# A change to a kernel

A Trainium2 kernel in Tile for eight cores. Each change is traced through the code before it is run; then its result is given, and at the end why.

## The inputs

From the reference program:

~~~python
D_MODEL = 2048
BATCH = 1
SEQ = 512
DEPTH = 1
GRID_W = 64
ROPE_THETA = 10000.0
Q_BLOCK = 128
EPS = 1e-6
HEAD_DIM = 128
HA = 8
HKV = 2
G_A = HA // HKV
HB = 8
QK_NOPE = 128
QK_ROPE = 64
V_DIM = 128
KV_RANK = 512
QK_B = QK_NOPE + QK_ROPE
W_QA = HA * HEAD_DIM
W_KA = HKV * HEAD_DIM
W_VA = HKV * HEAD_DIM
W_QB = HB * QK_B
W_CKV = KV_RANK
W_KPE = QK_ROPE
W_IN = W_QA + W_KA + W_VA + W_QB + W_CKV + W_KPE
MIX_A = HA * HEAD_DIM
MIX_B = HB * V_DIM
MIX_W = MIX_A + MIX_B
D_FF = 4 * D_MODEL
N_MOD = 6
kernel_name = "hybrid_gqa_mla_axialrope_block"
_drawn_inputs = setup_float32
def setup_float32(seed: int = 0) -> dict:
    key = jax.random.key(0)
    ks = jax.random.split(key, 20)
    f = jnp.float32
    def w(k, shape, fan_in):
        return jax.random.normal(k, shape, f) * (fan_in ** -0.5)
    def gain(k, shape):
        return 1.0 + 0.05 * jax.random.normal(k, shape, f)
    L = DEPTH
    return {
        "x": jax.random.normal(ks[0], (BATCH, SEQ, D_MODEL), f),
        "c": jax.random.normal(ks[1], (BATCH, D_MODEL), f),
        "w_ada": w(ks[2], (L, D_MODEL, N_MOD * D_MODEL), D_MODEL),
        "b_ada": 0.02 * jax.random.normal(ks[3], (L, N_MOD * D_MODEL), f),
        "g_pre_attn": gain(ks[4], (L, D_MODEL)),
        "w_in": w(ks[5], (L, D_MODEL, W_IN), D_MODEL),
        "g_q_a": gain(ks[6], (L, HEAD_DIM)),
        "g_k_a": gain(ks[7], (L, HEAD_DIM)),
        "g_ckv": gain(ks[8], (L, KV_RANK)),
        "w_kv_b": w(ks[9], (L, KV_RANK, HB * (QK_NOPE + V_DIM)), KV_RANK),
        "g_out_a": gain(ks[10], (L, MIX_A)),
        "g_out_b": gain(ks[11], (L, MIX_B)),
        "w_out": w(ks[12], (L, MIX_W, D_MODEL), MIX_W),
        "g_post_attn": gain(ks[13], (L, D_MODEL)),
        "g_pre_mlp": gain(ks[14], (L, D_MODEL)),
        "w_mlp_in": w(ks[15], (L, D_MODEL, D_FF), D_MODEL),
        "w_mlp_out": w(ks[16], (L, D_FF, D_MODEL), D_FF),
        "g_post_mlp": gain(ks[17], (L, D_MODEL)),
    }
def setup_float32(seed=0):
    import zlib
    import numpy as np
    out = dict(_drawn_inputs(seed))
    spreads = {}
    factors = {'g_pre_attn': 7.518,
     'g_q_a': 8.0,
     'g_k_a': 8.0,
     'g_ckv': 3.505,
     'g_out_a': 3.224,
     'g_out_b': 3.352}
    for name, (base, spread) in spreads.items():
        noise = np.random.default_rng([zlib.crc32(name.encode()), seed]).standard_normal(out[name].shape)
        drawn = base * np.exp(spread * noise) if base else spread * noise
        out[name] = __import__('jax').numpy.asarray(drawn.astype(out[name].dtype))
    for name, factor in factors.items():
        out[name] = (out[name] * factor).astype(out[name].dtype)
    return out
def setup_inputs():
    return {k: jnp.asarray(v).astype(jnp.bfloat16) for k, v in setup_float32(0).items()}
~~~

## The kernel

This version passes the check below.

~~~python
import numpy as np
import ml_dtypes
import concourse.bass as bass
from concourse import mybir
BF = mybir.dt.bfloat16
F32 = mybir.dt.float32
ALU = mybir.AluOpType
ACT = mybir.ActivationFunctionType
AX = mybir.AxisListType
RG = [list(range(8))]
ALL = ("core_a", "core_b", "hbm")
EPS = 1e-6
def input_shard_spec():
    return {
        "w_kv_b": (None, None, ALL),
        "w_mlp_in": (None, None, ALL),
        "w_mlp_out": (None, ALL, None),
    }
def _rope_np(dim):
    t = np.arange(512)
    row, col = (t // 64).astype(np.float32), (t % 64).astype(np.float32)
    half = dim // 2
    inv = np.float32(10000.0) ** (-np.arange(0, half, 2, dtype=np.float32) / np.float32(half))
    ar, ac = row[:, None] * inv, col[:, None] * inv
    ang = np.concatenate([ar, ar, ac, ac], axis=-1).astype(np.float32)
    def lay(a):
        return a.reshape(4, 128, dim).transpose(1, 0, 2).reshape(128, 4 * dim)
    return lay(np.cos(ang)).astype(np.float32), lay(np.sin(ang)).astype(np.float32)
def kernel(tc, ins, outs):
    nc = tc.nc
    V, S, G, T = nc.vector, nc.scalar, nc.gpsimd, nc.tensor
    out = outs[0]
    def gate(later, *earlier, sync=True):
        kind = mybir.DependencyClass.Sync if sync else mybir.DependencyClass.NoSync
        for e in earlier:
            tc.add_manual_dep(later.ins, e.ins.name, mybir.DependencyInfo(kind, mybir.DependencyReason.DATA), reason="pace")
    p = np.arange(128)
    ident = np.eye(128, dtype=np.float32)
    selY = np.zeros((128, 2, 32), np.float32)
    for t in range(2):
        for i in range(16):
            selY[np.arange(8) * 16 + i, t, t * 16 + i] = 1
    selX = np.zeros((8, 128, 2, 32), np.float32)
    for k in range(8):
        for t in range(2):
            for i in range(16):
                selX[k, 16 * k + i, t, 16 * t + i] = 1
    cb = np.concatenate([ident, selY.reshape(128, -1)], 1).astype(ml_dtypes.bfloat16)
    hh = (p[:, None] % 32 == p[None, :] % 32).astype(np.float32)
    cosA, sinA = _rope_np(128)
    cosB, sinB = _rope_np(64)
    cf = np.concatenate([np.full((128, 1), 1 / 16, np.float32), hh], 1).astype(np.float32)
    ctab = np.concatenate([cosA, sinA, cosB, sinB], 1).astype(np.float32)
    d_cb = nc.inline_tensor(cb, name="c_bf")
    d_cf = nc.inline_tensor(cf, name="c_f32")
    d_tab = nc.inline_tensor(ctab, name="c_tab")
    d_sx = nc.inline_tensor(selX.reshape(1024, 64).astype(ml_dtypes.bfloat16), name="c_selx")
    pid = nc.sync.partition_id()
    pidg = nc.gpsimd.partition_id()
    import contextlib
    es = contextlib.ExitStack()
    with es:
        sb = es.enter_context(tc.sbuf_pool(name="sb", bufs=1))
        ovp = es.enter_context(tc.sbuf_pool(name="ov", bufs=1))
        psp = es.enter_context(tc.psum_pool(name="ps", bufs=1))
        K = 1024
        def ov(shape, dt, name, kb):
            return ovp.tile(shape, dt, name=name, tag=name, offset=int(kb * K))
        def st(shape, dt=BF, name=None, tag=None, bufs=1):
            return sb.tile(shape, dt, name=name, tag=tag or name, bufs=bufs)
        def ps(name, shape, dt=F32, tag="acc"):
            return psp.tile(shape, dt, name=name, tag=tag, bufs={"acc": 4, "tp": 2, "sm": 2}[tag])
        def xchg(pairs, stream, **kw):
            with tc.collective(replica_groups=RG, shared_outs=[o[:] for o, _ in pairs], sems=len(pairs), stream=stream) as cc:
                incs = [cc.remote_dma_broadcast_einops(o[:], i, remote_sem=s, **kw) for (o, i), s in zip(pairs, cc.sems)]
                trig = list(cc.triggers)
                for (o, _), s, n in zip(pairs, cc.sems, incs):
                    cc.wait_inc(s, n, acquire=[o[:]])
            return trig
        nc.scalar.preload_act_table_set("natural_log_exp_and_others")
        ET = mybir.EngineType
        es.enter_context(tc.manual_schedule(engines={ET.PE, ET.Activation, ET.DVE, ET.Pool}))
        DS = nc.sync.dma_start
        ct = st([128, 16], BF, "ct")
        DS(out=ct[:], in_=ins["c"][0, :].rearrange("(p j) -> p j", j=16))
        consb = st([128, 192], BF, "consb")
        DS(out=consb[:, 0:128], in_=d_cb[:, 0:128])
        x = ov([128, 4, 2048], BF, "x", 0)
        xin = ins["x"][0].rearrange("(t p) d -> p t d", p=128)
        DS(out=x[:, 0, :], in_=xin[:, 0, :])
        consf = st([128, 129], F32, "consf")
        wa = ins["w_ada"][0].rearrange("(p j) n -> p j n", j=16)
        ada1 = [ov([128, 4, 512], BF, f"ada1_{k}", 64 + 4 * k) for k in range(4)]
        bsl = st([128, 6], BF, "bsl")
        ba = ins["b_ada"][0]
        for k in range(4):
            DS(out=ada1[k][:, :, 0:256], in_=wa[:, 4 * k:4 * k + 4, bass.ds(pid * 256, 256)])
            DS(out=ada1[k][:, :, 256:512], in_=wa[:, 4 * k:4 * k + 4, bass.ds(pid * 256 + 2048, 256)])
            if k == 0:
                DS(out=consf[:, 0:1], in_=d_cf[:, 0:1])
                DS(out=bsl[:, 0:2], in_=ba[bass.ds(pid * 256, 256)].rearrange("(j p) -> p j", p=128))
                DS(out=bsl[:, 2:4], in_=ba[bass.ds(pid * 256 + 2048, 256)].rearrange("(j p) -> p j", p=128))
                DS(out=bsl[:, 4:6], in_=ins["g_pre_attn"][0, bass.ds(pid * 256, 256)].rearrange("(j p) -> p j", p=128))
        for t in range(1, 4):
            DS(out=x[:, t, :], in_=xin[:, t, :])
        eps = st([128, 1], F32, "eps")
        V.memset(eps[:], EPS)
        ones = st([128, 128], BF, "ones")
        V.memset(ones[:], 1.0)
        identb = consb[:, 0:128]
        selYb = consb[:, 128:192].rearrange("p (t m) -> p t m", t=2)
        hhf = consf[:, 1:129]
        s16 = consf[:, 0:1]
        def rstd(o, ss, n, w):
            tmp = st([128, w], F32, "rstdtmp%d" % w, bufs=2)
            S.activation(tmp[:], ss, ACT.Ln, bias=eps[:, 0:1], scale=1.0 / n)
            S.activation(o, tmp[:], ACT.Exp, scale=-0.5)
        ca = st([128, 16], F32, "ca")
        ce = st([128, 16], F32, "ce")
        V.tensor_scalar(ce[:], ct[:], -1.0, 80.0, ALU.mult, ALU.min)
        S.activation(ce[:], ce[:], ACT.Exp)
        V.tensor_scalar(ce[:], ce[:], 1.0, None, ALU.add)
        V.reciprocal(ce[:], ce[:])
        V.tensor_tensor(ca[:], ce[:], ct[:], ALU.mult)
        chi = st([128, 16], BF, "chi")
        clo = st([128, 16], BF, "clo")
        V.tensor_copy(chi[:], ca[:])
        V.tensor_tensor(clo[:], ca[:], chi[:], ALU.subtract)
        crep = st([128, 16, 32], BF, "crep")
        V.tensor_copy(crep[:, :, 0:16], chi[:].unsqueeze(2).broadcast_to([128, 16, 16]))
        V.tensor_copy(crep[:, :, 16:32], clo[:].unsqueeze(2).broadcast_to([128, 16, 16]))
        def matvec(tiles, name):
            acc = ps("mv_" + name, [128, 512], tag="sm")
            for k in range(4):
                for q in range(4):
                    T.matmul(acc[32 * q:32 * q + 32, :], lhsT=crep[:, 4 * k + q, :], rhs=tiles[k][:, q, :],
                             start=(k == 0), stop=(k == 3))
            rows = ov([128, 512], F32, "mvrows" + name, 36 if name == "a" else 29)
            V.tensor_copy(rows[:], acc[:])
            return rows
        n_ev = [0]
        def evac(o, i, scale=None, e=None):
            n_ev[0] += 1
            if e == "S" or (e is None and n_ev[0] % 2):
                if scale is None:
                    return S.copy(o, i)
                return S.activation(o, i, ACT.Copy, scale=scale)
            if scale is None:
                return V.tensor_copy(o, i)
            return V.tensor_scalar(o, i, scale, None, ALU.mult)
        xT = ov([128, 16, 512], BF, "xT", 16)
        ssx = st([128, 4], F32, "ssx")
        rx = st([128, 4], F32, "rx")
        junkx = ov([128, 2048], BF, "junkx", 32)
        junk = st([128, 512], BF, "junk")
        def xsq(t):
            S.activation(junkx[:], x[:, t, :], ACT.Square, accum_out=ssx[:, t:t + 1])
        def xtr(t, gs, e):
            for g in gs:
                tp = ps("xtp", [128, 4, 128], BF, tag="acc")
                for c in range(4):
                    T.transpose(tp[:, c, :], x[:, t, (4 * g + c) * 128:(4 * g + c + 1) * 128], identb)
                evac(xT[:, 4 * g:4 * g + 4, 128 * t:128 * t + 128], tp[:], e=e[g % len(e)])
        xsq(0)
        xtr(0, range(4), "V")
        rows = matvec(ada1, "a")
        mps = ps("mps", [128, 4], tag="sm")
        for k in range(4):
            mpsw = T.matmul(mps[:, k:k + 1], lhsT=rows[:, 128 * k:128 * k + 128], rhs=s16, start=True, stop=True)
        modp = st([128, 4], F32, "modp")
        V.tensor_tensor(modp[:], mps[:], bsl[:, 0:4], ALU.add)
        modw = V.scalar_tensor_tensor(modp[:, 2:4], modp[:, 2:4], 1.0, bsl[:, 4:6], ALU.add, ALU.mult)
        modall = st([128, 8, 4], F32, "modall")
        xchg([(modall, modp[:])], None, repeat="R p f -> S p R f")
        xsq(1)
        xtr(1, range(4), "SV")
        xtr(2, range(4), "SV")
        xtr(3, range(4), "SV")
        shbf = st([128, 16], BF, "shbf")
        V.tensor_copy(shbf[:].rearrange("p (r j) -> p r j", j=2), modall[:, :, 0:2])
        shrep = [shbf[:, c:c + 1].broadcast_to([128, 128]) for c in range(16)]
        W = ov([128, 16, 520], BF, "W", 96)
        wi = ins["w_in"][0].rearrange("(c p) n -> p c n", p=128)
        for k in range(2):
            cs = slice(8 * k, 8 * k + 8)
            for d in (DS(out=W[:, cs, 0:64], in_=wi[:, cs, bass.ds(pid * 64 + 1024, 64)]),
                      DS(out=W[:, cs, 64:128], in_=wi[:, cs, bass.ds(pid * 64 + 3072, 64)]),
                      DS(out=W[:, cs, 128:136], in_=wi[:, cs, bass.ds(pid * 8 + 3584, 8)])):
                gate(d, mpsw)
        gqk = st([128, 2, 128], BF, "gqk")
        DS(out=gqk[:, 0, :], in_=ins["g_q_a"][0, :].partition_broadcast(128))
        DS(out=gqk[:, 1, :], in_=ins["g_k_a"][0, :].partition_broadcast(128))
        selX_ = st([128, 2, 32], BF, "selX")
        DS(out=selX_[:].rearrange("p a b -> p (a b)"), in_=d_sx[bass.ds(pid * 128, 128), :])
        tab = ov([128, 1536], F32, "tab", 112.5)
        DS(out=tab[:], in_=d_tab[:, :])
        DS(out=W[:, :, 136:264], in_=wi[:, :, bass.ds(pid * 128, 128)])
        DS(out=W[:, :, 264:520], in_=wi[:, :, bass.ds(pid * 192 + 1536, 256)])
        gcol = st([128, 2], BF, "gcol")
        DS(out=gcol[:, 0:1], in_=ins["g_out_a"][0, bass.ds(pid * 128, 128)].unsqueeze(1))
        DS(out=gcol[:, 1:2], in_=ins["g_out_b"][0, bass.ds(pid * 128, 128)].unsqueeze(1))
        gckv = st([128, 4], BF, "gckv")
        DS(out=gckv[:], in_=ins["g_ckv"][0].rearrange("(j p) -> p j", p=128))
        gcolf = st([128, 2], F32, "gcolf")
        gckvf = st([128, 4], F32, "gckvf")
        for c in range(16):
            evac(xT[:, c, :], xT[:, c, :], modall[:, c // 2, 2 + c % 2:3 + c % 2], e="V")
        xsq(2)
        xsq(3)
        rstd(rx[:], ssx[:], 2048, 4)
        t_cA = tab[:, 0:512].rearrange("p (t d) -> p t d", t=4)
        t_sA = tab[:, 512:1024].rearrange("p (t d) -> p t d", t=4)
        t_cB = tab[:, 1024:1280].rearrange("p (t d) -> p t d", t=4)
        t_sB = tab[:, 1280:1536].rearrange("p (t d) -> p t d", t=4)
        gtab = [ov([128, 4, 128], F32, f"gtab{k}", 118.5 + 2 * k) for k in range(4)]
        for k in range(2):
            gb = gqk[:, k, :].unsqueeze(1).broadcast_to([128, 4, 128])
            V.tensor_tensor(gtab[2 * k][:], t_cA, gb, ALU.mult)
            V.tensor_tensor(gtab[2 * k + 1][:], t_sA, gb, ALU.mult)
        psS = [ps(f"psS{t}", [128, 136]) for t in range(4)]
        bps = ps("bps", [128, 136], tag="sm")
        for c in range(16):
            T.matmul(bps[:], lhsT=shrep[c], rhs=W[:, c, 0:136], start=(c == 0), stop=(c == 15))
            for t in range(4):
                T.matmul(psS[t][:], lhsT=xT[:, c, 128 * t:128 * t + 128], rhs=W[:, c, 0:136], start=(c == 0), stop=(c == 15))
        bias = st([128, 456], F32, "bias")
        S.copy(bias[:, 0:136], bps[:])
        kvs = st([128, 4, 136], BF, "kvs")
        for t in range(4):
            kvw = V.scalar_tensor_tensor(kvs[:, t, :], psS[t][:], rx[:, t:t + 1], bias[:, 0:136], ALU.mult, ALU.add)
        kvg = ov([128, 8, 4, 136], BF, "kvg", 134.5)
        kvtrig = xchg([(kvg, kvs[:])], None, repeat="R p t f -> S p R t f")
        def proj(c0, c1, nm, tag):
            bp = ps("b" + nm, [128, c1 - c0], tag="sm")
            for c in range(16):
                T.matmul(bp[:], lhsT=shrep[c], rhs=W[:, c, c0:c1], start=(c == 0), stop=(c == 15))
            S.copy(bias[:, c0:c1], bp[:])
            def run(t):
                acc = ps("p" + nm, [128, c1 - c0], tag=tag)
                for c in range(16):
                    T.matmul(acc[:], lhsT=xT[:, c, 128 * t:128 * t + 128], rhs=W[:, c, c0:c1], start=(c == 0), stop=(c == 15))
                return acc
            return run
        big = []
        def bulk(first=None, **kw):
            d = DS(**kw)
            if first is not None:
                gate(d, first)
            if len(big) >= 3:
                gate(d, big[-3])
            big.append(d)
            return d
        wkv = st([128, 4, 256], BF, "wkv")
        bulk(first=kvtrig[0], out=wkv[:], in_=ins["w_kv_b"][0].rearrange("(c p) n -> p c n", p=128))
        wo = ov([128, 2, 2048], BF, "wo", 126.5)
        for h in range(2):
            bulk(first=kvtrig[0], out=wo[:, h, :], in_=ins["w_out"][0, bass.ds(pid * 128 + 1024 * h, 128), :])
        ada2 = []
        for gcp in range(2):
            tiles = [ov([128, 4, 512], BF, f"ada2_{gcp}_{k}", 64 + 16 * gcp + 4 * k) for k in range(4)]
            for k in range(4):
                for mm in range(2):
                    off = 2048 * (2 + 2 * gcp + mm)
                    bulk(out=tiles[k][:, :, 256 * mm:256 * mm + 256], in_=wa[:, 4 * k:4 * k + 4, bass.ds(pid * 256 + off, 256)])
            ada2.append(tiles)
        bcol = st([128, 4, 2], BF, "bcol")
        gcol3 = st([128, 3, 2], BF, "gcol3")
        for k, m in enumerate((2, 3, 4, 5)):
            gate(DS(out=bcol[:, k, :], in_=ba[bass.ds(pid * 256 + 2048 * m, 256)].rearrange("(j p) -> p j", p=128)), big[-4])
        for k, nm in enumerate(("g_post_attn", "g_pre_mlp", "g_post_mlp")):
            gate(DS(out=gcol3[:, k, :], in_=ins[nm][0, bass.ds(pid * 256, 256)].rearrange("(j p) -> p j", p=128)), big[-4])
        gate(DS(out=consb[:, 128:192], in_=d_cb[:, 128:192]), big[-4])
        gate(DS(out=consf[:, 1:129], in_=d_cf[:, 1:129]), big[-4])
        W1 = [ov([128, 8, 1024], BF, "W1a", 32), ov([128, 8, 1024], BF, "W1b", 48)]
        w1in = ins["w_mlp_in"][0].rearrange("(c p) n -> p c n", p=128)
        for c in range(8):
            bulk(out=W1[c // 4][:, 2 * (c % 4):2 * (c % 4) + 2, :], in_=w1in[:, 2 * c:2 * c + 2, :])
        def rope(o, src, ctab_, stab_, D, E, nm, rs=None):
            a = st([128, 4, D], F32, "ropeA%d" % D, bufs=1)
            b = st([128, 4, D], F32, "ropeB%d" % D, bufs=1)
            if rs is None:
                E.tensor_tensor(a[:], src, ctab_, ALU.mult)
                E.tensor_tensor(b[:], src, stab_, ALU.mult)
            else:
                for t in range(4):
                    E.scalar_tensor_tensor(a[:, t, :], src[:, t, :], rs[:, t:t + 1], ctab_[:, t, :], ALU.mult, ALU.mult)
                    E.scalar_tensor_tensor(b[:, t, :], src[:, t, :], rs[:, t:t + 1], stab_[:, t, :], ALU.mult, ALU.mult)
            f = D // 4
            av = a[:].rearrange("p t (h w f) -> p (t h) w f", w=2, f=f)
            bv = b[:].rearrange("p t (h w f) -> p (t h) w f", w=2, f=f)
            oview = o.rearrange("p t (h w f) -> p (t h) w f", w=2, f=f)
            E.tensor_tensor(oview[:, :, 0, :], av[:, :, 0, :], bv[:, :, 1, :], ALU.subtract)
            E.tensor_tensor(oview[:, :, 1, :], av[:, :, 1, :], bv[:, :, 0, :], ALU.add)
        def tpose4(dst, src, D, e):
            tp = ps("tp4", [128, 512], BF, tag="tp")
            for t in range(4):
                T.transpose(tp[0:D, 128 * t:128 * t + 128], src(t), identb)
            evac(dst, tp[0:D, :], e=e)
        qaf = ov([128, 4, 128], F32, "qaf", 144)
        qproj = proj(136, 264, "qa", "acc")
        for t in range(4):
            acc = qproj(t)
            V.scalar_tensor_tensor(qaf[:, t, :], acc[:], rx[:, t:t + 1], bias[:, 136:264], ALU.mult, ALU.add)
        xown = st([128, 2, 512], BF, "xown")
        def xownf(hf, e):
            gp = ps("xo", [128, 512], tag="sm")
            for t in range(2):
                for q in range(4):
                    T.matmul(gp[32 * q:32 * q + 32, :], lhsT=selX_[:, t, :], rhs=x[:, 2 * hf + t, 512 * q:512 * q + 512], start=(t == 0), stop=(t == 1))
            evac(xown[:, hf, :], gp[:], e=e)
        ssq = st([128, 4], F32, "ssq")
        rq = st([128, 4], F32, "rq")
        for t in range(4):
            S.activation(junk[:, 0:128], qaf[:, t, :], ACT.Square, accum_out=ssq[:, t:t + 1])
        rstd(rq[:], ssq[:], 128, 4)
        scA = st([128, 4], F32, "scA")
        nscA = st([128, 4], F32, "nscA")
        S.activation(scA[:], rq[:], ACT.Copy, scale=128 ** -0.5)
        S.activation(nscA[:], rq[:], ACT.Copy, scale=-(128 ** -0.5))
        qar = st([128, 4, 128], BF, "qar")
        rope(qar[:], qaf[:], gtab[0][:], gtab[1][:], 128, V, "qa")
        qn = st([128, 4, 128], BF, "qn")
        qpf = ov([128, 4, 64], F32, "qpf", 146)
        qprojb = proj(264, 456, "qb", "sm")
        def qbp(t):
            acc = qprojb(t)
            V.scalar_tensor_tensor(qn[:, t, :], acc[:, 0:128], rx[:, t:t + 1], bias[:, 264:392], ALU.mult, ALU.add)
            V.scalar_tensor_tensor(qpf[:, t, :], acc[:, 128:192], rx[:, t:t + 1], bias[:, 392:456], ALU.mult, ALU.add)
        qbp(0)
        ckT = ov([128, 4, 512], BF, "ckT", 151)
        def ckt(c, e):
            tp = ps("tpc", [128, 512], BF, tag="tp")
            for t in range(4):
                for o in range(2):
                    T.transpose(tp[64 * o:64 * o + 64, 128 * t:128 * t + 128], kvg[:, 2 * c + o, t, 64:128], identb)
            evac(ckT[:, c, :], tp[:], gckvf[:, c:c + 1], e=e)
        ssc = st([128, 4], F32, "ssc")
        rc = st([128, 4], F32, "rc")
        def sscf(t):
            S.activation(junk[:, 0:512].rearrange("p (r c) -> p r c", r=8), kvg[:, :, t, 64:128], ACT.Square, accum_out=ssc[:, t:t + 1])
        grp = (pidg // 4) * 2
        kaf = ov([128, 4, 128], F32, "kaf", 149)
        va = st([128, 4, 128], BF, "va")
        kpf = st([128, 4, 64], F32, "kpf")
        G.tensor_copy(kaf[:].rearrange("p t (r c) -> p r t c", r=2), kvg[:, bass.ds(grp, 2), :, 0:64])
        G.tensor_copy(kpf[:].rearrange("p t (r c) -> p r t c", r=8), kvg[:, :, :, 128:136])
        G.tensor_copy(va[:].rearrange("p t (r c) -> p r t c", r=2), kvg[:, bass.ds(grp + 4, 2), :, 0:64])
        G.tensor_copy(gckvf[:], gckv[:])
        kpr = st([128, 4, 64], BF, "kpr")
        rope(kpr[:], kpf[:], t_cB, t_sB, 64, G, "kp")
        ssk = st([128, 4], F32, "ssk")
        rk = st([128, 4], F32, "rk")
        for t in range(4):
            S.activation(junk[:, 0:128], kaf[:, t, :], ACT.Square, accum_out=ssk[:, t:t + 1])
        rstd(rk[:], ssk[:], 128, 4)
        kar = st([128, 4, 128], BF, "kar")
        ckt(0, "V")
        sscf(0)
        ckt(1, "S")
        qbp(1)
        rope(kar[:], kaf[:], gtab[2][:], gtab[3][:], 128, V, "ka", rk)
        sscf(1)
        sscf(2)
        ckt(2, "V")
        ckt(3, "S")
        sscf(3)
        rstd(rc[:], ssc[:], 512, 4)
        qaT = st([128, 512], BF, "qaT")
        kaT = st([128, 512], BF, "kaT")
        tpose4(qaT[:], lambda t: qar[:, t, :], 128, "V")
        xownf(0, "S")
        xownf(1, "S")
        tpose4(kaT[:], lambda t: kar[:, t, :], 128, "V")
        G.tensor_copy(gcolf[:], gcol[:])
        kvb = st([128, 4, 256], BF, "kvb")
        def kvmm(t, e):
            acc = ps("kvps", [128, 256], tag="sm")
            for c in range(4):
                T.matmul(acc[:], lhsT=ckT[:, c, 128 * t:128 * t + 128], rhs=wkv[:, c, :], start=(c == 0), stop=(c == 3))
            evac(kvb[:, t, :], acc[:], rc[:, t:t + 1], e=e)
        kpT = st([64, 512], BF, "kpT")
        knT = st([128, 512], BF, "knT")
        qnT = st([128, 512], BF, "qnT")
        qpT = st([64, 512], BF, "qpT")
        qpr = st([128, 4, 64], BF, "qpr")
        grows = ov([128, 4, 512], BF, "grows", 96)
        msend = st([128, 4, 2], F32, "msend")
        mgat = st([128, 8, 4, 2], F32, "mgat")
        mgb = st([128, 8, 4, 2], BF, "mgb")
        def gates_col(gcp, rows):
            mp = ps("mp", [128, 4], tag="tp")
            for k in range(4):
                T.matmul(mp[:, k:k + 1], lhsT=rows[:, 128 * k:128 * k + 128], rhs=s16, start=True, stop=True)
            V.tensor_tensor(msend[:, 2 * gcp:2 * gcp + 2, :].rearrange("p a b -> p (a b)"), mp[:], bcol[:, 2 * gcp:2 * gcp + 2, :].rearrange("p a b -> p (a b)"), ALU.add)
        def gates_send():
            V.tensor_tensor(msend[:, 0, :], msend[:, 0, :], gcol3[:, 0, :], ALU.mult)
            V.scalar_tensor_tensor(msend[:, 2, :], msend[:, 2, :], 1.0, gcol3[:, 1, :], ALU.add, ALU.mult)
            V.tensor_tensor(msend[:, 3, :], msend[:, 3, :], gcol3[:, 2, :], ALU.mult)
            xchg([(mgat, msend[:])], None, repeat="R p a b -> S p R a b")
        def gates_bc(m):
            if m == 0:
                V.tensor_copy(mgb[:], mgat[:])
            gp = ps("gp", [128, 512], tag="sm")
            for j in range(4):
                for q in range(4):
                    T.matmul(gp[32 * q:32 * q + 32, 128 * j:128 * j + 128], lhsT=mgb[:, 2 * q + j // 2, m, j % 2:j % 2 + 1].broadcast_to([128, 32]),
                             rhs=identb, start=True, stop=True)
            evac(grows[:, m, :], gp[:])
        scB = 192 ** -0.5
        rls = st([128, 2, 4], F32, "rls")
        Ps, PTs, oTs, zrs = {}, {}, {}, {}
        def score(u):
            h, t = u // 4, u % 4
            qs = slice(128 * t, 128 * t + 128)
            s_ps = ps("s_ps", [128, 512])
            if h == 0:
                T.matmul(s_ps[:], lhsT=qaT[:, qs], rhs=kaT[:], start=True, stop=True)
            else:
                T.matmul(s_ps[:], lhsT=qnT[:, qs], rhs=knT[:], start=True, stop=False)
                T.matmul(s_ps[:], lhsT=qpT[:, qs], rhs=kpT[:], start=False, stop=True)
            mx = st([128, 1], F32, "mx", bufs=4)
            V.reduce_max(mx[:], s_ps[:], axis=AX.X)
            nm = st([128, 1], F32, "nm", bufs=4)
            V.tensor_scalar(nm[:], mx[:], nscA[:, t:t + 1] if h == 0 else -scB, None, ALU.mult)
            P = st([128, 512], BF, "P", bufs=4)
            ls = st([128, 1], F32, "ls", bufs=8)
            S.activation(P[:], s_ps[:], ACT.Exp, bias=nm[:, 0:1], scale=scA[:, t:t + 1] if h == 0 else scB, accum_out=ls[:, 0:1])
            Ps[u] = (P, ls)
        def trans(u, e):
            h, t = u // 4, u % 4
            P, ls = Ps[u]
            if t % 2 == 0:
                PTs[u // 2] = st([128, 4, 256], BF, "PT", bufs=2)
            tp = ps("tpp", [128, 4, 128], BF, tag="tp")
            for c in range(4):
                T.transpose(tp[:, c, :], P[:, 128 * c:128 * c + 128], identb)
            evac(PTs[u // 2][:, :, 128 * (t % 2):128 * (t % 2) + 128], tp[:], e=e)
            V.reciprocal(rls[:, h, t:t + 1], ls[:])
        def pv(g):
            h = g // 2
            o_ps = ps("o_ps", [128, 256], tag="sm")
            for c in range(4):
                T.matmul(o_ps[:], lhsT=va[:, c, :] if h == 0 else kvb[:, c, 128:256], rhs=PTs[g][:, c, :], start=(c == 0), stop=(c == 3))
            oT = st([128, 256], BF, "oT", bufs=3)
            sq = st([128, 256], BF, "sq", bufs=3)
            V.tensor_scalar(oT[:], o_ps[:], gcolf[:, h:h + 1], None, ALU.mult)
            S.activation(sq[:], o_ps[:], ACT.Square)
            zs = [ov([128, 2050], BF, f"zs{g}{tt}", (0, 0, 8.125, 80.5)[g] + 4.0625 * tt) for tt in range(2)]
            oTs[g] = (oT, sq, zs)
        def zproj(g, tt, tag="acc"):
            h = g // 2
            oT, sq, zs = oTs[g]
            t = 2 * (g % 2) + tt
            r = rls[:, h, t:t + 1]
            sp = ps("ssp", [128, 1], tag="tp")
            T.matmul(sp[:], lhsT=sq[:, 128 * tt:128 * tt + 128], rhs=ones[:, 0:1], start=True, stop=True)
            V.tensor_scalar(zs[tt][:, 2048:2049], sp[:], r, r, ALU.mult, ALU.mult)
            V.tensor_copy(zs[tt][:, 2049:2050], ones[:, 0:1])
            for n in range(4):
                acc = ps("zacc", [128, 512], tag=tag)
                T.matmul(acc[:], lhsT=oT[:, 128 * tt:128 * tt + 128], rhs=wo[:, h, 512 * n:512 * n + 512], start=True, stop=True)
                evac(zs[tt][:, 512 * n:512 * n + 512], acc[:], r)
        ZR = [[16.25, 20.375, 24.5, 104], [64, 68.125, 72.25, 76.375]]
        def zsend(hf):
            pairs = []
            for h in range(2):
                zs = oTs[2 * h + hf][2]
                zr = [ov([128, 2050], BF, f"zr{h}{hf}{tt}", ZR[hf][2 * h + tt]) for tt in range(2)]
                pairs += [(zr[tt], zs[tt][:]) for tt in range(2)]
                zrs[2 * h + hf] = zr
            xchg(pairs, "z", rearrange="R (S i) c -> S (R i) c")
        def row_ss(src):
            ss = st([128, 1], F32, "rr", bufs=2)
            S.activation(junk[:], src, ACT.Square, accum_out=ss[:])
            hp = ps("hp", [128, 1], tag="tp")
            T.matmul(hp[:], lhsT=hhf, rhs=ss[:], start=True, stop=True)
            return hp
        def rstdb(o, ss, b):
            tmp = st([128, 1], F32, "rstdtmp1", bufs=2)
            S.activation(tmp[:], ss, ACT.Ln, bias=b[:, 0:1], scale=1.0 / 2048)
            S.activation(o, tmp[:], ACT.Exp, scale=-0.5)
        x1s, h2g = {}, {}
        htrig = []
        def post(hf):
            ssz = ps("ssz", [128, 2], tag="tp")
            psz = []
            for h in range(2):
                zr = zrs[2 * h + hf]
                pz = ps(f"pz{h}", [128, 512], tag="sm")
                for tt in range(2):
                    for q in range(4):
                        T.matmul(pz[32 * q:32 * q + 32, :], lhsT=selYb[:, tt, :], rhs=zr[tt][:, 512 * q:512 * q + 512], start=(tt == 0), stop=(tt == 1))
                for tt in range(2):
                    for q in range(4):
                        T.matmul(ssz[32 * q:32 * q + 32, h:h + 1], lhsT=selYb[:, tt, :], rhs=zr[tt][:, 2048:2049], start=(tt == 0), stop=(tt == 1))
                psz.append(pz)
            za = ov([128, 512], F32, f"za{hf}", 89 + 2 * hf)
            S.copy(za[:], psz[0][:])
            lab = st([128, 2], F32, "lab", bufs=2)
            S.activation(lab[:], ssz[:], ACT.Ln, bias=eps[:, 0:1], scale=1.0 / 1024)
            ebias = st([128, 1], F32, "ebias", bufs=2)
            V.tensor_scalar(ebias[:], ssz[:, 1:2], EPS / 1024, EPS * EPS, ALU.mult, ALU.add)
            rat = st([128, 1], F32, "rat", bufs=2)
            V.tensor_tensor(rat[:], lab[:, 1:2], lab[:, 0:1], ALU.subtract)
            S.activation(rat[:], rat[:], ACT.Exp, scale=0.5)
            zt = ov([128, 512], F32, f"zt{hf}", 155)
            V.scalar_tensor_tensor(zt[:], za[:], rat[:, 0:1], psz[1][:], ALU.mult, ALU.add)
            yield
            rz = st([128, 1], F32, "rz", bufs=2)
            hp = row_ss(zt[:])
            V.tensor_tensor(zt[:], zt[:], grows[:, 0, :], ALU.mult)
            rstdb(rz[:], hp[:], ebias)
            x1 = ov([128, 512], F32, f"x1_{hf}", 151 + 2 * hf)
            V.scalar_tensor_tensor(x1[:], zt[:], rz[:, 0:1], xown[:, hf, :], ALU.mult, ALU.add)
            x1s[hf] = x1
            yield
            r2 = st([128, 1], F32, "r2", bufs=2)
            hp = row_ss(x1[:])
            V.tensor_tensor(zt[:], x1[:], grows[:, 2, :], ALU.mult)
            rstdb(r2[:], hp[:], eps)
            h2 = st([128, 512], BF, "h2", bufs=1)
            V.scalar_tensor_tensor(h2[:], zt[:], r2[:, 0:1], grows[:, 1, :], ALU.mult, ALU.add)
            yield
            tp = ps("h2tp", [128, 4, 128], BF, tag="tp")
            for j in range(4):
                T.transpose(tp[:, j, :], h2[:, 128 * j:128 * j + 128], identb)
            hs = st([128, 4, 128], BF, "h2s", bufs=2)
            S.copy(hs[:, 0:2, :], tp[:, 0:2, :])
            V.tensor_copy(hs[:, 2:4, :], tp[:, 2:4, :])
            hg = ov([128, 8, 4, 128], BF, f"h2g{hf}", (112.5, 134.5)[hf])
            htrig.extend(xchg([(hg, hs[:])], "h", repeat="R p j f -> S p R j f"))
            h2g[hf] = hg
        uT = ov([128, 8, 512], BF, "uT", 142.5)
        def mlp1(hf, m):
            acc = ps("uacc", [128, 256])
            for q in range(4):
                for j in range(4):
                    kc = 4 * q + j
                    T.matmul(acc[:].rearrange("p (r f) -> p r f", r=8), lhsT=W1[kc // 8][:, kc % 8, 128 * m:128 * m + 128],
                             rhs=h2g[hf][:, :, j, 32 * q:32 * q + 32], start=(kc == 0), stop=(kc == 15))
            ur = st([128, 256], BF, "ur", bufs=2)
            S.activation(ur[:].rearrange("p (t r i) -> p r t i", t=2, r=8), acc[:].rearrange("p (r t i) -> p r t i", r=8, t=2), ACT.Relu)
            V.tensor_tensor(uT[:, m, 256 * hf:256 * hf + 256], ur[:], ur[:], ALU.mult)
        yrs, ypss = {}, {}
        def mlp2(hf, n):
            ys = ov([128, 2, 512], BF, f"ys{hf}{n}", 64 + 2 * n + 8 * hf)
            yr = ov([128, 2, 512], BF, f"yr{hf}{n}", 80 + 2 * n + 8 * hf)
            for tt in range(2):
                t = 2 * hf + tt
                acc = ps("yacc", [128, 512])
                for m in range(8):
                    T.matmul(acc[:], lhsT=uT[:, m, 128 * t:128 * t + 128], rhs=W2[m // 4][:, m % 4, 512 * n:512 * n + 512], start=(m == 0), stop=(m == 7))
                evac(ys[:, tt, :], acc[:])
            xchg([(yr, ys[:])], "y", rearrange="R (S i) t c -> S (R i) t c")
            yrs[hf, n] = yr
        def ysum(hf, n):
            if hf not in ypss:
                ypss[hf] = ps(f"Y{hf}", [128, 512], tag="sm")
            for tt in range(2):
                T.matmul(ypss[hf][32 * n:32 * n + 32, :], lhsT=selYb[:, tt, :], rhs=yrs[hf, n][:, tt, :], start=(tt == 0), stop=(tt == 1))
        def final(hf, yps):
            ry = st([128, 1], F32, "ry", bufs=2)
            hp = row_ss(yps[:])
            of = ov([128, 512], F32, f"of{hf}", 104 + 2 * hf)
            V.tensor_tensor(of[:], yps[:], grows[:, 3, :], ALU.mult)
            rstdb(ry[:], hp[:], eps)
            ob = ov([128, 512], BF, f"ob{hf}", 108 + hf)
            V.scalar_tensor_tensor(ob[:], of[:], ry[:, 0:1], x1s[hf][:], ALU.mult, ALU.add)
            og = ov([128, 8, 512], BF, f"og{hf}", (112.5, 134.5)[hf])
            xchg([(og, ob[:])], "o", repeat="R p f -> S p R f")
            for q in range(4):
                for tt in range(2):
                    r0 = 256 * hf + 128 * tt
                    eng = (nc.sync, nc.scalar)[tt] if hf else nc.sync
                    eng.dma_start(out=out[0, r0:r0 + 128, 512 * q:512 * q + 512].rearrange("(r i) c -> i r c", i=16),
                                  in_=og[32 * q + 16 * tt:32 * q + 16 * tt + 16, :, :])
        for u in range(4):
            score(u)
        kvmm(0, "V")
        kvmm(1, "S")
        qbp(2)
        kvmm(2, "V")
        kvmm(3, "S")
        trans(0, "V")
        qbp(3)
        rope(qpr[:], qpf[:], t_cB, t_sB, 64, G, "qp")
        trans(1, "S")
        tpose4(kpT[:], lambda t: kpr[:, t, :], 64, "V")
        tpose4(knT[:], lambda t: kvb[:, t, 0:128], 128, "S")
        pv(0)
        trans(2, "V")
        tpose4(qnT[:], lambda t: qn[:, t, :], 128, "S")
        rows0 = matvec(ada2[0], "b0")
        trans(3, "S")
        tpose4(qpT[:], lambda t: qpr[:, t, :], 64, "V")
        score(4)
        score(5)
        score(6)
        score(7)
        pv(1)
        rows1 = matvec(ada2[1], "b1")
        gates_col(0, rows0)
        trans(4, "S")
        gates_col(1, rows1)
        gates_send()
        trans(5, "V")
        pv(2)
        zproj(0, 0)
        trans(6, "S")
        zproj(0, 1)
        trans(7, "V")
        zproj(2, 0)
        zproj(2, 1)
        zsend(0)
        pv(3)
        gates_bc(0)
        zproj(1, 0)
        gates_bc(1)
        gates_bc(2)
        zproj(1, 1)
        p0, p1 = post(0), post(1)
        for _ in range(4):
            next(p0, None)
        zproj(3, 0)
        zproj(3, 1)
        zsend(1)
        W2 = [ov([128, 4, 2048], BF, f"W2_{k}", 16 * k) for k in range(2)]
        w2in = ins["w_mlp_out"][0].rearrange("(c p) n -> p c n", p=128)
        for k in range(2):
            for m in range(4):
                bulk(first=htrig[0] if k == 0 and m < 3 else None, out=W2[k][:, m, :], in_=w2in[:, 4 * k + m, :])
        gates_bc(3)
        for m in range(8):
            mlp1(0, m)
            if 2 <= m <= 5:
                next(p1, None)
        for m in range(8):
            mlp1(1, m)
        mlp2(0, 0)
        mlp2(0, 1)
        for n in range(2, 4):
            mlp2(0, n)
            ysum(0, n - 2)
        mlp2(1, 0)
        ysum(0, 2)
        mlp2(1, 1)
        ysum(0, 3)
        final(0, ypss[0])
        for n in range(2, 4):
            mlp2(1, n)
            ysum(1, n - 2)
        ysum(1, 2)
        ysum(1, 3)
        final(1, ypss[1])
~~~

## The check

Each version is built for the chip and then run in the instruction-level simulator with its race detector on. The run must end, and the outputs must be finite and agree with the reference within bounds. A version can fail by a data race, a semaphore race, a deadlock, NaN or inf, wrong values, a read of memory that it has not written, or a refusal by the build. The simulator fills memory that was never written with NaN and refuses most reads of bytes that still belong to an earlier tile. Tile gives a tile its slot at its first write; tiles of one tag take their slots in the order in which the code first writes them, while other ready work may be reordered; a deadlock over slots is found when the kernel is built. The race detector takes semaphore waits and drains, with what follows from them, as order. Queue order serves between TensorE's matmuls and transposes, except in the row-tile case below; on another engine it does not order a compute instruction's write after an earlier compute instruction's read, whatever the distance. It also counts as data races, when nothing orders them, two engines on one PSUM bank and 32-partition quadrant, reads included; two matmuls from different row tiles of one tiling mode into one bank and quadrant; and two Pool instructions in which different Q7 cores both read or both write the same 16 partitions, the cores being counted from each operand's start partition. A wait on an engine's compute instruction covers its earlier compute instructions. Most reads of SBUF or PSUM bytes last written under another tensor's name are refused, padding included.

## Change 1, to the kernel above

~~~diff
--- before.py
+++ after.py
@@ -126,6 +126,9 @@
         clo = st([128, 16], BF, "clo")
         V.tensor_copy(chi[:], ca[:])
         V.tensor_tensor(clo[:], ca[:], chi[:], ALU.subtract)
+        chl = st([128, 16, 2], BF, "chl")
+        V.tensor_copy(chl[:, :, 0], chi[:])
+        V.tensor_copy(chl[:, :, 1], clo[:])
         crep = st([128, 16, 32], BF, "crep")
         V.tensor_copy(crep[:, :, 0:16], chi[:].unsqueeze(2).broadcast_to([128, 16, 16]))
         V.tensor_copy(crep[:, :, 16:32], clo[:].unsqueeze(2).broadcast_to([128, 16, 16]))
@@ -163,12 +166,15 @@
                 evac(xT[:, 4 * g:4 * g + 4, 128 * t:128 * t + 128], tp[:], e=e[g % len(e)])
         xsq(0)
         xtr(0, range(4), "V")
-        rows = matvec(ada1, "a")
-        mps = ps("mps", [128, 4], tag="sm")
+        mps = ps("mps", [128, 4, 2], tag="sm")
         for k in range(4):
-            mpsw = T.matmul(mps[:, k:k + 1], lhsT=rows[:, 128 * k:128 * k + 128], rhs=s16, start=True, stop=True)
+            for q in range(4):
+                for b in range(4):
+                    mpsw = T.matmul(mps[:, b, :], lhsT=ada1[k][:, q, 128 * b:128 * b + 128], rhs=chl[:, 4 * k + q, :],
+                                    start=(k + q == 0), stop=(k == 3 and q == 3))
         modp = st([128, 4], F32, "modp")
-        V.tensor_tensor(modp[:], mps[:], bsl[:, 0:4], ALU.add)
+        V.tensor_tensor(modp[:], mps[:, :, 0], bsl[:, 0:4], ALU.add)
+        V.tensor_tensor(modp[:], modp[:], mps[:, :, 1], ALU.add)
         modw = V.scalar_tensor_tensor(modp[:, 2:4], modp[:, 2:4], 1.0, bsl[:, 4:6], ALU.add, ALU.mult)
         modall = st([128, 8, 4], F32, "modall")
         xchg([(modall, modp[:])], None, repeat="R p f -> S p R f")
@@ -354,27 +360,24 @@
             S.activation(junk[:, 0:128], kaf[:, t, :], ACT.Square, accum_out=ssk[:, t:t + 1])
         rstd(rk[:], ssk[:], 128, 4)
         kar = st([128, 4, 128], BF, "kar")
-        ckt(0, "V")
+        ckt(0, "S")
         sscf(0)
+        rope(kar[:], kaf[:], gtab[2][:], gtab[3][:], 128, V, "ka", rk)
         ckt(1, "S")
-        qbp(1)
-        rope(kar[:], kaf[:], gtab[2][:], gtab[3][:], 128, V, "ka", rk)
-        sscf(1)
-        sscf(2)
-        ckt(2, "V")
-        ckt(3, "S")
-        sscf(3)
-        rstd(rc[:], ssc[:], 512, 4)
         qaT = st([128, 512], BF, "qaT")
         kaT = st([128, 512], BF, "kaT")
         tpose4(qaT[:], lambda t: qar[:, t, :], 128, "V")
-        xownf(0, "S")
-        xownf(1, "S")
+        qbp(1)
+        sscf(1)
+        sscf(2)
+        ckt(2, "S")
         tpose4(kaT[:], lambda t: kar[:, t, :], 128, "V")
+        sscf(3)
+        rstd(rc[:], ssc[:], 512, 4)
         G.tensor_copy(gcolf[:], gcol[:])
         kvb = st([128, 4, 256], BF, "kvb")
         def kvmm(t, e):
-            acc = ps("kvps", [128, 256], tag="sm")
+            acc = ps("kvps", [128, 256], tag=("sm", "tp")[t % 2])
             for c in range(4):
                 T.matmul(acc[:], lhsT=ckT[:, c, 128 * t:128 * t + 128], rhs=wkv[:, c, :], start=(c == 0), stop=(c == 3))
             evac(kvb[:, t, :], acc[:], rc[:, t:t + 1], e=e)
@@ -550,74 +553,87 @@
                 acc = ps("yacc", [128, 512])
                 for m in range(8):
                     T.matmul(acc[:], lhsT=uT[:, m, 128 * t:128 * t + 128], rhs=W2[m // 4][:, m % 4, 512 * n:512 * n + 512], start=(m == 0), stop=(m == 7))
-                evac(ys[:, tt, :], acc[:])
+                if hf == 1 and n == 3:
+                    S.copy(ys[:, tt, 0:256], acc[:, 0:256])
+                    V.tensor_copy(ys[:, tt, 256:512], acc[:, 256:512])
+                else:
+                    evac(ys[:, tt, :], acc[:])
             xchg([(yr, ys[:])], "y", rearrange="R (S i) t c -> S (R i) t c")
             yrs[hf, n] = yr
-        def ysum(hf, n):
+        def ysum(hf, ns):
             if hf not in ypss:
                 ypss[hf] = ps(f"Y{hf}", [128, 512], tag="sm")
             for tt in range(2):
-                T.matmul(ypss[hf][32 * n:32 * n + 32, :], lhsT=selYb[:, tt, :], rhs=yrs[hf, n][:, tt, :], start=(tt == 0), stop=(tt == 1))
+                for n in ns:
+                    T.matmul(ypss[hf][32 * n:32 * n + 32, :], lhsT=selYb[:, tt, :], rhs=yrs[hf, n][:, tt, :], start=(tt == 0), stop=(tt == 1))
         def final(hf, yps):
             ry = st([128, 1], F32, "ry", bufs=2)
             hp = row_ss(yps[:])
             of = ov([128, 512], F32, f"of{hf}", 104 + 2 * hf)
             V.tensor_tensor(of[:], yps[:], grows[:, 3, :], ALU.mult)
             rstdb(ry[:], hp[:], eps)
-            ob = ov([128, 512], BF, f"ob{hf}", 108 + hf)
-            V.scalar_tensor_tensor(ob[:], of[:], ry[:, 0:1], x1s[hf][:], ALU.mult, ALU.add)
-            og = ov([128, 8, 512], BF, f"og{hf}", (112.5, 134.5)[hf])
-            xchg([(og, ob[:])], "o", repeat="R p f -> S p R f")
-            for q in range(4):
-                for tt in range(2):
-                    r0 = 256 * hf + 128 * tt
-                    eng = (nc.sync, nc.scalar)[tt] if hf else nc.sync
-                    eng.dma_start(out=out[0, r0:r0 + 128, 512 * q:512 * q + 512].rearrange("(r i) c -> i r c", i=16),
-                                  in_=og[32 * q + 16 * tt:32 * q + 16 * tt + 16, :, :])
+            r0 = 256 * hf
+            pairs = []
+            for e in range(2):
+                sl = slice(256 * e, 256 * e + 256)
+                ob = ov([128, 256], BF, f"ob{hf}{e}", 108 + hf + 0.5 * e)
+                V.scalar_tensor_tensor(ob[:], of[:, sl], ry[:, 0:1], x1s[hf][:, sl], ALU.mult, ALU.add)
+                og = ov([128, 8, 256], BF, f"og{hf}{e}", (112.5, 134.5)[hf] + 4 * e)
+                pairs.append((og, ob[:]))
+            xchg(pairs, "o", repeat="R p f -> S p R f")
+            for e in range(2):
+                for q in range(4):
+                    for tt in range(2):
+                        r0 = 256 * hf + 128 * tt
+                        eng = (nc.sync, nc.scalar)[tt] if hf else nc.sync
+                        eng.dma_start(out=out[0, r0:r0 + 128, 512 * q + 256 * e:512 * q + 256 * e + 256].rearrange("(r i) c -> i r c", i=16),
+                                      in_=pairs[e][0][32 * q + 16 * tt:32 * q + 16 * tt + 16, :, :])
         for u in range(4):
             score(u)
+        ckt(3, "V")
+        xownf(0, "S")
+        qbp(2)
         kvmm(0, "V")
         kvmm(1, "S")
-        qbp(2)
         kvmm(2, "V")
         kvmm(3, "S")
-        trans(0, "V")
         qbp(3)
         rope(qpr[:], qpf[:], t_cB, t_sB, 64, G, "qp")
+        trans(0, "V")
+        xownf(1, "S")
         trans(1, "S")
         tpose4(kpT[:], lambda t: kpr[:, t, :], 64, "V")
         tpose4(knT[:], lambda t: kvb[:, t, 0:128], 128, "S")
-        pv(0)
         trans(2, "V")
         tpose4(qnT[:], lambda t: qn[:, t, :], 128, "S")
-        rows0 = matvec(ada2[0], "b0")
+        pv(0)
         trans(3, "S")
         tpose4(qpT[:], lambda t: qpr[:, t, :], 64, "V")
         score(4)
         score(5)
         score(6)
         score(7)
+        rows0 = matvec(ada2[0], "b0")
         pv(1)
+        zproj(0, 0, "sm")
+        trans(4, "S")
+        trans(5, "V")
+        zproj(0, 1)
+        pv(2)
         rows1 = matvec(ada2[1], "b1")
+        trans(6, "S")
+        zproj(2, 0)
+        trans(7, "V")
+        zproj(2, 1)
+        zsend(0)
         gates_col(0, rows0)
-        trans(4, "S")
         gates_col(1, rows1)
         gates_send()
-        trans(5, "V")
-        pv(2)
-        zproj(0, 0)
-        trans(6, "S")
-        zproj(0, 1)
-        trans(7, "V")
-        zproj(2, 0)
-        zproj(2, 1)
-        zsend(0)
         pv(3)
-        gates_bc(0)
         zproj(1, 0)
-        gates_bc(1)
-        gates_bc(2)
         zproj(1, 1)
+        for m in range(3):
+            gates_bc(m)
         p0, p1 = post(0), post(1)
         for _ in range(4):
             next(p0, None)
@@ -626,29 +642,26 @@
         zsend(1)
         W2 = [ov([128, 4, 2048], BF, f"W2_{k}", 16 * k) for k in range(2)]
         w2in = ins["w_mlp_out"][0].rearrange("(c p) n -> p c n", p=128)
-        for k in range(2):
+        def w2load(k):
             for m in range(4):
-                bulk(first=htrig[0] if k == 0 and m < 3 else None, out=W2[k][:, m, :], in_=w2in[:, 4 * k + m, :])
+                bulk(first=htrig[k] if m < 3 else None, out=W2[k][:, m, :], in_=w2in[:, 4 * k + m, :])
+        w2load(0)
         gates_bc(3)
         for m in range(8):
             mlp1(0, m)
             if 2 <= m <= 5:
                 next(p1, None)
+        w2load(1)
         for m in range(8):
             mlp1(1, m)
-        mlp2(0, 0)
-        mlp2(0, 1)
-        for n in range(2, 4):
+        for n in range(4):
             mlp2(0, n)
-            ysum(0, n - 2)
         mlp2(1, 0)
-        ysum(0, 2)
+        ysum(0, range(4))
         mlp2(1, 1)
-        ysum(0, 3)
         final(0, ypss[0])
-        for n in range(2, 4):
-            mlp2(1, n)
-            ysum(1, n - 2)
-        ysum(1, 2)
-        ysum(1, 3)
+        mlp2(1, 2)
+        mlp2(1, 3)
+        ysum(1, range(3))
+        ysum(1, [3])
         final(1, ypss[1])
~~~

### Trace

1. The hunks, in order.
- Hunk 1 adds `chl` [128,16,2] bf16 (64 B per partition), two VectorE copies.
- Hunk 2 replaces `matvec(ada1, "a")` by matmuls straight into `mps` [128,4,2] (one "sm" bank) and splits the VectorE add in two.
- Hunk 3 reorders `ckt`, `rope`, `qbp`, `sscf`, `tpose4`, changes evacuation engines, and puts odd `kvps` tiles in tag "tp".
- Hunk 4 splits the last `ys` evacuation over ScalarE and VectorE, gives `ysum` a list with `tt` outside, and splits `ob`/`og` and the final exchange in two.
- The same hunk reorders the attention phase: `rows0`, `rows1`, `gates_col`, `zproj`, `zsend`, `gates_bc`.
- Hunk 5 splits the W2 loads by `htrig[k]` and reorders `mlp2`/`ysum`.

2. `chl`: `chi` and `clo` are written by VectorE before the two copies. The copies write both columns of all 16 entries, so every byte of `chl[:, 4*k+q, :]` is written before a matmul reads it. Operands are bf16 in SBUF, and 64 bytes do not matter for space. Closed.

3. `mps`: does `start=(k + q == 0)` suit four interleaved groups? The output is 128 partitions by 2 columns for each b, all in one 2 KiB bank and all four quadrants.
- First trip k=0, q=0: b=0 starts and sets bits on columns 0-1. b=1 starts; the Trainium skill's PSUM page says that such a start clears the written bits of the whole bank over the quadrants written, so columns 0-1 lose their bits. b=2 and b=3 do the same. Afterwards only columns 6-7 have bits.
- Next trip k=0, q=1: b=0 has no start and finds its bits clear, so it overwrites; so do b=1 and b=2. b=3 adds.
- Middle trips, such as k=2, q=1, add everywhere. Last trip k=3, q=3 adds everywhere.

Columns b=0,1,2 therefore lack the j=0 slice: 128 of 2048 products. That hits both shift halves and one of two scale halves. One sixteenth of the variance of the modulation is gone, about a quarter of its standard deviation, which reaches `modall`, `xT` and the projections. On a chip, values stay finite but wrong. This is a fault, if the run gets that far.

4. Hunk 3: does the "tp" use starve? Tag "tp" has two slots. `ckt(0,"S")` needs `gckvf`, from Pool, and ScalarE evacuates it. `rope(kar)` needs `rk`, computed by ScalarE before `ckt(0)`. `kar` is then transposed after. `ckt(3,"V")` comes after `score(3)` and before any `kvmm`, and `kvmm` reads `ckT` only after it. `rc` follows `sscf(3)`. `kvps` in "tp" (t=1,3) is evacuated by ScalarE using `rc`, already computed. No engine waits on its own later work here.

5. Attention order: P and PT slots. `score(4)` takes the P slot of u=0, freed by `trans(0)` earlier. `trans(4)` first writes PTs[2] into the slot of PTs[0], freed by `pv(0)`. `trans(6)` takes that of PTs[1], freed by `pv(1)`. `oT` has three slots; `pv(3)` needs g=0's, whose `zproj(0,0)` and `zproj(0,1)` precede. All close.

6. Are `rows0` and `rows1` in separate bytes? `rows = ov([128, 512], F32, "mvrows" + name, 36 if name == "a" else 29)`. Names are "b0" and "b1", so both sit at 29 KiB, 2 KiB each: identical bytes. `rows1` can take its place at its first write, `V.tensor_copy(rows[:], acc[:])`, only when `rows0` is released, which needs its last reader: the four matmuls of `gates_col(0, rows0)`.
- Before the change, `rows1 = matvec(...)` is followed at once by `gates_col(0, rows0)`. TensorE goes on past the matvec matmuls to those readers with nothing between, and the VectorE copy then proceeds.
- After the change, the code runs `rows1`, `trans(6, "S")`, `zproj(2, 0)`, `trans(7, "V")`, `zproj(2, 1)`, `zsend(0)`, then `gates_col(0, rows0)`.

7. Can TensorE reach `gates_col(0)` while VectorE is stopped at the `rows1` copy? The block is under `manual_schedule` for PE, Activation, DVE and Pool, taken here to keep written order on those engines.
- `trans(6)`: `tpp` takes one "tp" slot; ScalarE evacuates it. Its `V.reciprocal` is queued behind the stopped copy.
- `zproj(2, 0)`: `ssp` takes the other "tp" slot; its reader `V.tensor_scalar(zs[tt][:, 2048:2049], sp[:], ...)` is behind the copy, so the slot stays held. Its four `zacc` tiles take the four "acc" slots; VectorE's share of their evacuations is stuck.
- `trans(7, "V")`: `tpp` takes the slot freed by `trans(6)`; its evacuation is on VectorE, stuck.
- `zproj(2, 1)`: `ssp` needs a third "tp" slot. Both are held by tiles that only VectorE releases.

So TensorE stops at the `ssp` matmul of `zproj(2, 1)`, before `gates_col(0, rows0)`. VectorE waits for `rows0` readers on TensorE; TensorE waits for VectorE. The cycle is closed whatever the timing, and a slot deadlock is found when the kernel is built. Independently, `mp` itself takes a "tp" slot in the same order.

8. Remaining places. Split `ys`: two engines read one bank, but Tile serialises a same-bank pair within a tile. `ysum` with `tt` outside starts each n in its own quadrant, so no bits are lost, unlike step 3. `ob` pieces are 512 B at 0.5 KiB steps, and `og` pieces 4 KiB at 4 KiB steps, so neither pair overlaps. W2_1 loads gate on `htrig[1]`, appended when p1's fourth `next` runs at m=5, before `w2load(1)`. These close.

9. Weighing. Two faults stand: the `mps` start flags and the cycle over the 29 KiB rows. The second is met first, since the build orders slots before any value exists. The forecast is a deadlock between the `rows1` copy on VectorE and `gates_col(0, rows0)` on TensorE; should the scheduler be free to move VectorE's evacuations ahead of that copy, the `mps` fault would be left instead.

Verdict before the run: it deadlocks (chance of passing: 2 in 100).

### Result

The version deadlocked.

~~~text
concourse.bass_interp.DeadlockException: Deadlock detected!
Tile mvrowsb1_1154 (needed by I-1155, InstTensorCopy from kernel.py::142) is waiting for a slot of tag 'mvrowsb1' (without tag= or offset=, a tile's tag is its name) of pool 'ov' (bufs=1); live tiles on the bytes of that tag's free slots: mvrowsb0_1066.
Tile ssp_1187 (needed by I-1188, InstMatmult from kernel.py::459) is waiting for a slot of tag 'tp' of pool 'ps' (bufs=2); all of that tag's slots are held by ssp_1164, tpp_1180.
If the tiles on a line above must be live at the same time, raise bufs= for their tag or give some of them another tag.
If tiles on the same bytes must be live at the same time, give one of them other bytes, for example with offset= or a larger ring window.
Core 0, ins I-1163, InstReciprocal from kernel.py::441 deadlocked waiting for instruction I-1155, InstTensorCopy from kernel.py::142 to start in instruction I-1163
Core 0, ins I-1166, InstTensorScalarPtr from kernel.py::460 deadlocked waiting for instruction I-1163, InstReciprocal from kernel.py::441 to start in instruction I-1166
Core 0, ins I-1167, InstTensorCopy from kernel.py::461 deadlocked waiting for instruction I-1166, InstTensorScalarPtr from kernel.py::460 to start in instruction I-1167
Core 0, ins I-1170, InstTensorScalarPtr from kernel.py::153 deadlocked waiting for instruction I-1167, InstTensorCopy from kernel.py::461 to start in instruction I-1170
Core 0, ins I-1176, InstTensorScalarPtr from kernel.py::153 deadlocked waiting for instruction I-1170, InstTensorScalarPtr from kernel.py::153 to start in instruction I-1176
Core 0, ins I-1185, InstTensorCopy from kernel.py::152 deadlocked waiting for instruction I-1176, InstTensorScalarPtr from kernel.py::153 to start in instruction I-1185
Core 0, ins I-1186, InstReciprocal from kernel.py::441 deadlocked waiting for instruction I-1185, InstTensorCopy from kernel.py::152 to start in instruction I-1186
[cut]
~~~

## Trying a fix

Steps 6 and 7 found this: mvrowsb1_1154 waits at I-1155 for mvrowsb0_1066, while ssp_1187 waits behind ssp_1164 and tpp_1180, whose readers I-1166 and I-1185 queue behind I-1155. The readers of `rows0` must precede those transposes. Step 3's lost `mps` partial sums also need sequential groups.

~~~diff
--- before.py
+++ after.py
@@ -168,7 +168,7 @@
         xtr(0, range(4), "V")
         mps = ps("mps", [128, 4, 2], tag="sm")
-        for k in range(4):
-            for q in range(4):
-                for b in range(4):
+        for b in range(4):
+            for k in range(4):
+                for q in range(4):
                     mpsw = T.matmul(mps[:, b, :], lhsT=ada1[k][:, q, 128 * b:128 * b + 128], rhs=chl[:, 4 * k + q, :],
                                     start=(k + q == 0), stop=(k == 3 and q == 3))
@@ -622,4 +622,5 @@
         pv(2)
         rows1 = matvec(ada2[1], "b1")
+        gates_col(0, rows0)
         trans(6, "S")
         zproj(2, 0)
@@ -627,5 +628,4 @@
         zproj(2, 1)
         zsend(0)
-        gates_col(0, rows0)
         gates_col(1, rows1)
         gates_send()
~~~

TensorE now reaches the four `rows0` readers straight after the matvec; their `mp` slot depends only on VectorE work ahead of the `rows1` copy, so that copy can proceed. Each `mps` column pair finishes its 16 matmuls before the next start clears bits, as `ssz` already does, and data stays. No tile or byte is added. The remaining risk is a hidden fault in the reordered attention, the W2 loads or the split final exchange; those orders recount cleanly, so a pass is likely. Chance of passing: 82 in 100.

The patched version passed the check.

The pass confirms the two changes together and tests neither alone; it was not run on a chip. The patch cures the fault. It gives up the `b`-innermost order: three groups now wait behind `b=0`, which needs all four `ada1` tiles, and `gates_col(0, rows0)` again precedes `zsend(0)`. "must precede those transposes" and "need" are too strong: separate bytes for the rows, or one start on the first `mps` matmul and one stop on the last, would also serve.

## Why change 1 failed

Two tiles on the same bytes cannot both be live: the later one's first write waits for the earlier one's last reader, which here is on another engine. Before the change `gates_col(0, rows0)` followed the second matvec directly, so TensorE needed no slot in between that the stopped VectorE had to free.

For `mps`, a start clears the written bits of its whole bank over the quadrants written, so no group may be half summed when another starts. `mps` had been one finished matmul per column.

On a chip. The build stops while the instructions are being ordered, so no program exists and nothing reaches a chip.

The trace in hindsight. Steps 6 and 7 decided it: the shared 29 KiB offset, then the third "tp" request. The message confirms both. One figure in step 3 is loose: a quarter of the standard deviation is the size of the missing part, while the sum without it loses only about 3 percent of its own.

Step 7 took it that `manual_schedule` keeps written order; the chain of waits settles it for VectorE, and with it the closing doubt in step 9.

Step 3's second fault was never run: the build stopped first, and the patched version, with `b` outermost, no longer has it. The pass agrees with that reading but does not show what the old order would have given.

To carry over. When work is moved between the first write of a tile and the last read of an earlier tile on the same bytes, follow both engines' queues through the moved work. Count the slots it takes whose release needs the engine that waits.
